# A change to a kernel

A Trainium2 kernel in Tile. Each change is traced through the code before it is run; then its result is given, and at the end why.

## The inputs

From the reference program:

~~~python
D_MODEL = 1024
BATCH = 1
SEQ = 1024
DEPTH = 1
DEC_BATCH = 8
DEC_SEQ = 1
PAST_LEN = 8192
PAGE_SIZE = 128
LRU_WIDTH = D_MODEL
LRU_BLOCKS = 16
LRU_BLOCK = LRU_WIDTH // LRU_BLOCKS
CONV_W = 4
LRU_C = 8.0
N_HEADS = 16
N_KV = 4
HEAD_DIM = D_MODEL // N_HEADS
GROUP = N_HEADS // N_KV
WINDOW = 128
Q_W = N_HEADS * HEAD_DIM
KV_W = N_KV * HEAD_DIM
N_MEM = 256
N_XHEADS = 4
XHEAD_DIM = D_MODEL // N_XHEADS
XW = N_XHEADS * XHEAD_DIM
N_BRANCH = 3
D_FF = -(-8 * D_MODEL // (3 * 256)) * 256
LN_EPS = 1e-5
ALPHA = (2 * DEPTH) ** 0.25
BETA = (8 * DEPTH) ** -0.25
COL_WIDTHS = (LRU_WIDTH, LRU_WIDTH, Q_W, KV_W, KV_W, XW, N_BRANCH * D_MODEL)
SPLIT_IDX = [int(c) for c in np.cumsum(COL_WIDTHS)[:-1]]
IN_COLS = int(sum(COL_WIDTHS))
kernel_name = "hybrid_rglru_swa_memxattn_decode_step"
_drawn_inputs = setup_inputs
def setup_inputs(seed: int = 0) -> dict:
    key = jax.random.key(seed)
    ks = iter(jax.random.split(key, 40))
    nrm = lambda shape, s=1.0: jax.random.normal(next(ks), shape, jnp.float32) * s
    L = DEPTH
    a_init = jax.random.uniform(next(ks), (L, LRU_WIDTH), jnp.float32, 0.9, 0.999)
    return {
        "x_prompt": nrm((BATCH, SEQ, D_MODEL)),
        "x_sample": nrm((DEC_BATCH, DEC_SEQ, D_MODEL)),
        "state_conv": nrm((L, DEC_BATCH, CONV_W - 1, LRU_WIDTH)),
        "state_h": nrm((L, DEC_BATCH, LRU_WIDTH)),
        "cache_win_k": nrm((L, DEC_BATCH, WINDOW, N_KV, HEAD_DIM)),
        "cache_win_v": nrm((L, DEC_BATCH, WINDOW, N_KV, HEAD_DIM)),
        "cache_mem_k": nrm((L, DEC_BATCH, N_MEM, N_XHEADS, XHEAD_DIM)),
        "cache_mem_v": nrm((L, DEC_BATCH, N_MEM, N_XHEADS, XHEAD_DIM)),
        "mem_prompt": nrm((BATCH, N_MEM, D_MODEL)),
        "w_mem_kv": nrm((L, D_MODEL, 2 * XW), D_MODEL ** -0.5),
        "w_in": nrm((L, D_MODEL, IN_COLS), D_MODEL ** -0.5),
        "b_gates": nrm((L, N_BRANCH, D_MODEL), 0.02),
        "conv_w": nrm((L, CONV_W, LRU_WIDTH), CONV_W ** -0.5),
        "conv_b": nrm((L, LRU_WIDTH), 0.02),
        "lru_wa": nrm((L, LRU_BLOCKS, LRU_BLOCK, LRU_BLOCK), LRU_BLOCK ** -0.5),
        "lru_ba": nrm((L, LRU_WIDTH), 0.02),
        "lru_wx": nrm((L, LRU_BLOCKS, LRU_BLOCK, LRU_BLOCK), LRU_BLOCK ** -0.5),
        "lru_bx": nrm((L, LRU_WIDTH), 0.02),
        "lru_lambda": jnp.log(a_init) - jnp.log1p(-a_init),
        "sinks": nrm((L, N_HEADS), 0.5),
        "w_branch": nrm((L, N_BRANCH, D_MODEL, D_MODEL), D_MODEL ** -0.5),
        "w_out": nrm((L, D_MODEL, D_MODEL), BETA * D_MODEL ** -0.5),
        "ln1_g": 1.0 + nrm((L, D_MODEL), 0.02),
        "ln1_b": nrm((L, D_MODEL), 0.02),
        "w_gate_up": nrm((L, D_MODEL, 2 * D_FF), D_MODEL ** -0.5),
        "w_down": nrm((L, D_FF, D_MODEL), BETA * D_FF ** -0.5),
        "ln2_g": 1.0 + nrm((L, D_MODEL), 0.02),
        "ln2_b": nrm((L, D_MODEL), 0.02),
    }
def setup_inputs(seed=0):
    import zlib
    import numpy as np
    out = dict(_drawn_inputs(seed))
    spreads = {}
    factors = {'b_gates': 37.608,
     'lru_ba': 8.0,
     'lru_bx': 7.369,
     'sinks': 30.685,
     'ln1_g': 2.716,
     'ln1_b': 2.797,
     'ln2_g': 7.88,
     'ln2_b': 8.752}
    for name, (base, spread) in spreads.items():
        noise = np.random.default_rng([zlib.crc32(name.encode()), seed]).standard_normal(out[name].shape)
        drawn = base * np.exp(spread * noise) if base else spread * noise
        out[name] = __import__('jax').numpy.asarray(drawn.astype(out[name].dtype))
    for name, factor in factors.items():
        out[name] = (out[name] * factor).astype(out[name].dtype)
    return out
~~~

## The kernel

This version passes the check below. Parts that the changes do not touch are left out, as marked.

~~~python
import math
from collections import deque
from contextlib import ExitStack
from functools import partial
from itertools import accumulate, chain
import concourse.bass as bass
import concourse.tile as tile
from concourse import mybir
F32 = mybir.dt.float32
F32R = mybir.dt.float32r
AF = mybir.ActivationFunctionType
ALU = mybir.AluOpType
# ... lines 13 to 28 left out
NA = 384
# ... lines 30 to 66 left out
V_BG, V_CW, V_CB, V_BA, V_BX, V_LAM = 0, 24, 56, 64, 72, 80
V_G1, V_B1, V_G2, V_B2, V_SNK, V_SNKD, V_EPS, V_N = 88, 96, 104, 112, 120, 136, 137, 138
class Builder:
# ... lines 70 to 72 left out
        self.io = io
# ... lines 74 to 87 left out
    def split_scaled(self, hi, lo, src, scale):
        nc = self.nc
        nc.scalar.mul(hi, src, scale)
        nc.vector.scalar_tensor_tensor(lo, src, scale, hi.bitcast(F32), op0=ALU.mult, op1=ALU.subtract)
# ... lines 92 to 121 left out
    def branch_rows(self, br, c):
        act = self.act.setdefault(br, [[None] * 3 for _ in range(KT)])
        t0, n = CH[c]
        for k in range(KT):
# ... lines 126 to 129 left out
            queue = self.nc.gpsimd if br != "c" and c < 2 else self.nc.sync
            queue.dma_start(lo.bitcast(F32), self.scr[br][:, k, t0:t0 + n])
# ... lines 132 to 151 left out
    def setup(self):
        nc, ctx, tc, io = self.nc, self.ctx, self.tc, self.io
        self.cst = ctx.enter_context(tc.tile_pool(name="cst", bufs=1))
# ... lines 155 to 158 left out
        self.vec = self.cst.tile([P, V_N], F32, name="vec")
        nc.vector.memset(self.ones.bitcast(F32), 1.0 / D)
        self.shift = self.cst.tile([P, P], F32R, name="shift")
        nc.vector.memset(self.shift.bitcast(F32), -1.0 / 256)
        idle = self.bank("o", "idle")[:, :P]
        for _ in range(WARM):
            nc.tensor.matmul(idle, self.ones, self.ones, start=True, stop=True)
    def load_consts(self):
        nc, io = self.nc, self.io
        nc.sync.dma_start(self.ident, io["cst"][:, 0:P])
    def zt(self, name):
        return self.z.tile([P, T], F32, tag="z", name=name, bufs=9)
    def opening(self):
        nc, io, tc = self.nc, self.io, self.tc
        for j in range(4 * len(T_ROOMS)):
            self.tp.tile([P, 4, QS], F32R, tag=f"t{j}", name=f"troom{j}", bufs=1)
        self.ts = [[None] * 7, [None] * 7]
        self.xraw, self.xt, x = {}, {}, {}
        w = {}
        def weight(u, m):
            src = io["win"][36 + 2 * u + m]
            held = u and self.t_room(4, m, f"w{u}{m}")
            for e in range(2):
                n = 512 - (u + m + e == 0) * 384
                raw = self.half_raw(src[:, e * 512:e * 512 + n], n, f"wo{u}{m}{e}")
                if u:
                    hi, lo = (a.rearrange("p k n -> p (k n)")[:, e * 512:(e + 1) * 512] for a in held)
                else:
                    hi, lo = self.half_pair(f"wo{u}{m}{e}_")
                self.split(hi[:, :n], lo[:, :n], raw[:, :n])
                if n < 512:
                    yield
                    nc.sync.dma_start(raw[:, n:], src[:, n:512])
                    self.split(hi[:, n:], lo[:, n:], raw[:, n:])
                yield [(hi[:, i:i + P], lo[:, i:i + P]) for i in range(0, 512, P)]
        def piece(q, kh, parts=(4,)):
            th, p = q // 2, q % 2
            raw = self.zt(f"x{kh}{q}")
            src = io["xQ"][kh, q]
            i = {(0, 0): 0, (1, 0): 3, (1, 1): 5}.get((kh, th))
            hi, lo = self.t_room(6 if i is None else i, p, f"t{kh}{q}")
            self.xraw[kh, th, p] = raw
            x[kh, q] = hi, lo
            if i is not None:
                self.ts[p][i] = hi, lo
            for n, k in zip(parts, accumulate(parts, initial=0)):
                cut = slice(k * QN, (k + n) * QN)
                self.x_loaded = nc.sync.dma_start(raw[:, cut], src[:, cut]).ins
                self.split(hi[:, k:k + n, :QN], lo[:, k:k + n, :QN], raw[:, cut].rearrange("p (k n) -> p k n", n=QN))
                yield
        def bank(q, u, m):
            return self.bank(("mm", "s", "t")[(2 * u + m) % 3], f"uo{u}{m}_{q}")[:, :QN]
        def rows(q, kh):
            return [tuple(a[:, k, :QN] for a in x[kh, q]) for k in range(4)]
        def gated(q, u, m, ps):
            t = self.w1.tile([P, QN], F32, tag=("p1s", "p5s")[m], name=f"uot{u}{m}_{q}", bufs=2)
            g = 2 * u + m
            nc.scalar.activation(t, ps, AF.Tanh, bias=self.hbg[:, g:g + 1], scale=0.5)
            nc.sync.dma_start(self.scr["g"][:, g, q * QN:(q + 1) * QN], t)
        def products(q, u):
            for m in range(2):
                ps = bank(q, u, m)
                self.mm3(ps, list(zip(w[u, m], rows(q, 0) + rows(q, 1))))
                gated(q, u, m, ps)
        def half(ps, kh, ws):
            for k, ((sh, sl), (xh, xl)) in enumerate(zip(ws, rows(0, kh))):
                mm = partial(nc.tensor.matmul, ps, skip_group_check=kh > 0)
                mm(sh, xh, start=kh + k == 0, stop=False)
                mm(sh, xl, start=False, stop=False)
                mm(sl, xh, start=False, stop=k == 3)
        tiles = [(u, m) for u in OPENING for m in range(2)]
        self.hbg = self.cst.tile([P, 24], F32, name="hbg")
        made = {t: weight(*t) for t in tiles}
        ps, firsts = {}, {}
        for kh in range(2):
            for n, t in enumerate(tiles):
                xs = piece(0, kh, (1, 1, 2) if kh == 0 else (2, 2)) if n == 0 else ()
                if n + kh == 0:
                    next(made[t])
                    next(xs)
                ws = next(made[t])
# ... lines 240 to 248 stand in the diff
                    gated(0, *t, ps[t])
                else:
                    firsts[t] = ws
        for q in PIECES[1:]:
            for kh in range(2):
                list(piece(q, kh))
        with tc.issue_after(self.x_loaded):
            self.load_consts()
            self.load_lru()
        for u in OPENING:
            products(PIECES[1], u)
        for p in range(2):
            self.x_sums(p)
            for u in OPENING:
                products(PIECES[2 + p], u)
    def t_room(self, i, p, name):
        at = 4 * T_ROOMS.index(i) + 2 * p
        return [self.tp.tile([P, 4, QS], F32R, tag=f"t{at + e}", name=f"{name}{x}", bufs=1) for e, x in enumerate("hl")]
    def x_keep(self, i, p, src, sign=1.0):
        hi, lo = self.t_room(i, p, f"ts{i}{p}")
        self.ts[p][i] = hi, lo
        src = src.rearrange("p (k n) -> p k n", k=4)
        split = self.split if sign > 0 else partial(self.split_scaled, scale=sign)
        split(hi[:, :, :QN], lo[:, :, :QN], src)
    def x_sums(self, p):
        nc = self.nc
        x = lambda kh, th: self.xraw[kh, th, p]
        def both(name, a, b, op=ALU.subtract):
            self.xt[name, p] = self.zt(f"{name}_{p}")
            nc.vector.tensor_tensor(self.xt[name, p], a, b, op)
            return self.xt[name, p]
        self.x_keep(1, p, both("t1", x(0, 0), x(0, 1)))
        t3 = both("t3", x(1, 1), x(0, 1))
        t2 = both("t2", t3, x(0, 0), ALU.add)
        self.x_keep(2, p, t2, -1.0)
        both("t4", t2, x(1, 0))
    def fast_load(self, u, src0, src1):
        h = D // 2
        st = {"raw": [[None, None], [None, None]], "u": u}
        def load(*halves):
            for j, e in halves:
                src = (src0, src1)[j]
                st["raw"][j][e] = self.half_raw(src[:, e * h:(e + 1) * h], h, f"ur{u}_{j}{e}")
        st["load"] = load
        return st
    def fast_quarter(self, st, i):
        nc, ((a11, a12), (a21, a22)), u = self.nc, st["raw"], st["u"]
        if i in (1, 2, 4, 5):
            src = self.ws.tile([P, D // 2], F32, tag="sum", name=f"us{u}_{i}", bufs=self.sums)
            a, b = {1: (a21, a22), 2: (st.get(1), a11), 4: (a11, a21), 5: (st.get(2), a12)}[i]
            nc.vector.tensor_add(src, a, b)
            st[i] = src
        else:
            src = {0: a11, 3: a12, 6: a22}[i]
        hi, lo = self.half_pair(f"u{u}_{i}")
        self.split(hi, lo, src)
        st["q", i] = hi, lo
    def fast_product(self, st, i, p, ts, ps, opens):
        nc = self.nc
        sh, sl = st["q", i]
        th, tl = ts[p][i]
        mm = partial(nc.tensor.matmul, ps, skip_group_check=not opens)
        for k in range(4):
            w, xh, xl = slice(k * P, (k + 1) * P), th[:, k, :QN], tl[:, k, :QN]
            mm(sh[:, w], xh, start=opens and k == 0, stop=False)
            mm(sh[:, w], xl, start=False, stop=False)
            self.last_mm = mm(sl[:, w], xh, start=False, stop=k == 3).ins
    def fast_step(self, st, i, ts, finish):
        nc, u = self.nc, st["u"]
        cols = lambda th, p: slice(HT * th + QN * p, HT * th + QN * (p + 1))
        small = lambda tag, p: self.w1.tile([P, QN], F32, tag=tag, name=f"{tag}{u}_{p}", bufs=2)
        if i == 3:
            st["za"] = self.zt(f"za{u}")
        if i == 4:
            st["zb"] = self.zt(f"zb{u}")
        for p in range(2):
            if i == 0:
                st["b", p] = self.bank("mm", f"ub{u}_{p}")[:, :QN]
            elif i == 1:
                st["d", p] = self.bank("t", f"ud{u}_{p}")[:, :QN]
            elif i == 3:
# ... lines 330 to 336 left out
            elif i == 3:
                self.last_vec = nc.vector.tensor_add(st["za"][:, cols(0, p)], c, st["s", 0, p]).ins
            elif i == 4:
                self.last_vec = nc.vector.scalar_tensor_tensor(st["zb"][:, cols(1, p)], b, -1.0, st["s", 1, p],
                                                               op0=ALU.mult, op1=ALU.subtract).ins
            elif i == 5:
# ... lines 343 to 356 left out
        nc, io, tc = self.nc, self.io, self.tc
# ... lines 358 to 398 left out
    def spill(self, z, m, name, scale):
# ... lines 400 to 402 left out
        nc.scalar.mul(hp.bitcast(F32R), zp, scale)
        nc.vector.scalar_tensor_tensor(zp.bitcast(F32R), zp, scale, hp, op0=ALU.mult, op1=ALU.subtract)
# ... lines 405 to 407 left out
        nc, io = self.nc, self.io
# ... lines 409 to 428 left out
        nc, io = self.nc, self.io
# ... lines 430 to 437 left out
        nc, io = self.nc, self.io
# ... lines 439 to 482 left out
    def mem_scores(self, h, half, q, mk):
        nc = self.nc
        out = []
        for pr in range(2):
# ... lines 487 to 496 left out
            for u in range(2):
                nc.scalar.activation(p[:, u * 256:(u + 1) * 256], s[:, u * 256:(u + 1) * 256], AF.Exp,
                                     bias=st[:, u:u + 1], scale=1.0, accum_out=st[:, 2 + u:3 + u])
# ... lines 500 to 569 left out
    def win_scores(self, kv, ops, b):
# ... lines 571 to 581 left out
        for pr in range(2):
# ... lines 583 to 588 left out
            for u in range(2):
                g = 2 * pr + u
                nc.vector.tensor_tensor_reduce(pg[g], s[:, u * 256:u * 256 + n], msk, 1.0, snk[:, g:g + 1],
                                               ALU.add, ALU.min, st[:, g:g + 1])
        for g in range(4):
            x = p[:, g, :n + 1]
            nc.scalar.activation(x, x, AF.Exp, bias=st[:, g:g + 1], scale=-1.0, accum_out=st[:, 4 + g:5 + g])
# ... lines 596 to 615 left out
    def win_values(self, kv, vs, b, pp):
# ... lines 617 to 626 left out
        for i in range(2):
            dst = self.scr["s"][:, 2 * kv + i, b * P:(b + 1) * P].rearrange("(e d) t -> d e t", e=2)
            nc.sync.dma_start(dst, ob[:, i * 256:(i + 1) * 256].rearrange("p (e t) -> p e t", e=2))
# ... lines 630 to 649 left out
    def product(self, step, br, m, c, wb, gate):
# ... lines 651 to 654 left out
        dst = self.M[m][:, t0:t0 + n]
        if step == 0:
            nc.vector.scalar_tensor_tensor(dst, t, 1.0, ps, op0=ALU.add, op1=ALU.mult)
            return
        self.last_vec = nc.vector.scalar_tensor_tensor(t, t, 1.0, ps, op0=ALU.add, op1=ALU.mult).ins
        nc.vector.tensor_add(dst, dst, t)
        if step == 2:
            hi, lo = self.hl(m, t0, n)
            self.split(hi, lo, dst)
            self.merged[m][c] = (hi, lo)
    def branch(self, step, br):
# ... lines 666 to 669 left out
        for m, c in order:
            if br == "a" and m == 0 and c:
                self.load_branch(br, c)
            elif (br, m, c) in ROWS_AT:
# ... lines 674 to 684 left out
    def lru_consts(self):
        nc = self.nc
        lam = self.vec[:, V_LAM:V_LAM + KT]
# ... lines 688 to 692 left out
        nc.vector.tensor_scalar_mul(self.nsnk, self.vec[:, V_SNK:V_SNK + 16], -1.0)
        nc.vector.tensor_scalar_mul(self.hba, self.vec[:, V_BA:V_BA + 8], 0.5)
        nc.vector.tensor_scalar_mul(self.hbx, self.vec[:, V_BX:V_BX + 8], 0.5)
        nc.vector.scalar_tensor_tensor(t, lam, -1.0, lam, op0=ALU.mult, op1=ALU.max)
        nc.scalar.activation(e, t, AF.Exp, scale=-1.0)
# ... lines 698 to 706 left out
        nc.vector.tensor_scalar(t, lam, -1.0, 0.0, op0=ALU.mult, op1=ALU.max)
        nc.vector.scalar_tensor_tensor(t, acc, 2.0, t, op0=ALU.mult, op1=ALU.add)
# ... lines 709 to 722 left out
        nc, io = self.nc, self.io
# ... lines 724 to 727 left out
    def lru(self, m, xr, yr):
        nc, io, vec = self.nc, self.io, self.vec
        col = lambda base: vec[:, base + m:base + m + 1]
# ... lines 731 to 735 left out
        nc.scalar.activation(xc, xr, AF.Identity, bias=col(V_CB), scale=cw[3])
        buf = self.scv[:, m, :, :]
        for i in (2, 1, 0):
            d = 3 - i
            stt(xc[:, d:TP], xr[:, :TP - d], cw[i], xc[:, d:TP], op0=ALU.mult, op1=ALU.add)
            stt(xc[:, TP:T], buf[:, i, :], cw[i], xc[:, TP:T], op0=ALU.mult, op1=ALU.add)
# ... lines 742 to 748 left out
        for c, (t0, n) in enumerate(THIRDS):
# ... lines 750 to 752 left out
            for j, (dst, hb) in enumerate(((a, self.hba), (ti, self.hbx))):
                ps = self.bank("o", f"g{m}_{j}_{c}")[:, :n]
                self.mm3(ps, [((wgh[:, j * P:(j + 1) * P], wgl[:, j * P:(j + 1) * P]), (xch, xcl))])
                nc.scalar.activation(dst[:, t0:t0 + n], ps, AF.Tanh, bias=hb[:, m:m + 1], scale=0.5)
                yield
        sp2, sp4n = self.sp2[:, m:m + 1], self.sp4n[:, m:m + 1]
        stt(ti, ti, 1.0, xc, op0=ALU.add, op1=ALU.mult)
        th = self.zt(f"th{m}")
        nc.scalar.activation(th, a, AF.Tanh, bias=sp2, scale=sp2)
        yield
        nc.scalar.activation(a, a, AF.Exp, bias=sp4n, scale=sp4n)
# ... lines 764 to 766 left out
        stt(th, a, 1.0, th, op0=ALU.add, op1=ALU.mult)
        yield
        stt(sq, a, 1.0, sq, op0=ALU.add, op1=ALU.mult)
        nc.gpsimd.tensor_scalar(a, th, -1.0, 1.0, op0=ALU.mult, op1=ALU.add)
        yield
        stt(ti, ti, 0.5, sq, op0=ALU.mult, op1=ALU.mult)
        yield
        nc.vector.tensor_tensor_scan(sq[:, :TP], a[:, :TP], ti[:, :TP], 0.0, op0=ALU.mult, op1=ALU.add)
# ... lines 775 to 780 left out
        nc.scalar.activation(g, yr, AF.Square, scale=GELU_A)
        yield
        stt(g, g, 1.0, yr, op0=ALU.add, op1=ALU.mult)
        nc.scalar.activation(g, g, AF.Tanh, scale=GELU_C)
        yield
        stt(g, g, 1.0, yr, op0=ALU.add, op1=ALU.mult)
        yield
        stt(g, sq, 0.5, g, op0=ALU.mult, op1=ALU.mult)
# ... lines 789 to 797 left out
    def dec_mem(self, h):
        nc, io, ph = self.nc, self.io, self.dp
# ... lines 800 to 820 left out
        for b in range(NB):
# ... lines 822 to 824 left out
            for kt in range(2):
                junk = ph.tile([P, 256], F32, tag="dj", name=f"dcj{b}_{h}_{kt}", bufs=1)
                nc.vector.scalar_tensor_tensor(junk, kk[:, kt * 256:(kt + 1) * 256], 1.0,
                                               qb[:, (b % 2) * 256:(b % 2 + 1) * 256], op0=ALU.mult, op1=ALU.mult,
# ... lines 829 to 837 left out
        nc.scalar.activation(pr, ps[:NB, :256], AF.Exp, bias=st[:NB, 0:1], scale=1.0, accum_out=st[:NB, 1:2])
# ... lines 839 to 846 left out
        for b in range(NB):
# ... lines 848 to 850 left out
            for f in range(2):
                junk = ph.tile([P, 256], F32, tag="dj", name=f"dcw{b}_{h}_{f}", bufs=1)
                nc.vector.scalar_tensor_tensor(junk, vv[:, f * 256:(f + 1) * 256], 1.0,
                                               pb[:, (b % 2) * 256:(b % 2 + 1) * 256], op0=ALU.mult, op1=ALU.mult,
# ... lines 855 to 857 left out
    def dec_heads(self, dst, src, to):
        nc = self.nc
        half = lambda r: slice(r * 64, r * 64 + 64)
        for e in range(2):
            for r in range(2):
                for j in range(2):
                    m = 4 * j + 2 * e
                    if to:
                        nc.vector.tensor_copy(dst[half(e), :, j, e, r::2].rearrange("p b i -> p i b"),
                                              src[half(r), m:m + 2, :])
                    else:
                        nc.scalar.copy(dst[half(r), m:m + 2, :], src[half(e), :, j, e, r::2].rearrange("p b i -> p i b"))
    def dec_load(self, what):
        nc, io, kd = self.nc, self.io, self.kd.rearrange("p (m b) -> p m b", b=NB)
# ... lines 872 to 883 left out
        nc, io, dp = self.nc, self.io, self.dp
# ... lines 885 to 907 left out
    def dec_win_softmax(self):
        nc, dp = self.nc, self.dp
        ps = self.bank("mm", "dst")
# ... lines 911 to 913 left out
        snk = self.vec[:, V_SNKD:V_SNKD + 1]
# ... lines 915 to 917 left out
        nc.scalar.activation(pr, ps[:, :P], AF.Exp, bias=st[:, 0:1], scale=1.0, accum_out=st[:, 1:2])
        nc.scalar.activation(st[:, 2:3], snk, AF.Exp, bias=st[:, 0:1], scale=1.0)
# ... lines 920 to 926 left out
        nc, io, dp = self.nc, self.io, self.dp
# ... lines 928 to 967 left out
    def layer_norm(self, c, r, s1, gcol, emit, name, late=False, bank="o"):
# ... lines 969 to 976 left out
            nc.scalar.activation(sq, r[m], AF.Square)
            if m:
                nc.vector.tensor_add(s2, s2, sq)
            if m % 4 == 3:
                yield
        var = self.col_mean(s2, n, f"{name}va{c}", bank)
        rs = ph.tile([P, CW], F32, tag="s2", name=f"{name}rs{c}", bufs=1)[:, :n]
        nc.scalar.activation(rs, var, AF.Sqrt, bias=self.vec[:, V_EPS:V_EPS + 1])
        if late:
            yield
        nc.vector.reciprocal(rs, rs)
        for m in range(KT):
            nc.vector.scalar_tensor_tensor(r[m], r[m], self.vec[:, gcol + m:gcol + m + 1], rs, op0=ALU.mult,
                                           op1=ALU.mult)
            emit(m, r[m])
            if m == 3:
                yield
    def norm_step(self):
        if self.norm is not None:
            with self.tc.issue_after(self.last_mm):
                next(self.norm, None)
    def norm_start(self, norm):
        self.norm = norm
        next(norm)
    def last_layer_norm(self, n, r, product, gcol, emit, view):
        nc, ph = self.nc, self.ph
        ones = self.ones.bitcast(F32)
        tile_ = lambda tag, name, bufs: view(ph.tile([P, n], F32, tag=tag, name=name, bufs=bufs))
        s1, s2 = tile_("s1", "ls1", 1), tile_("s2", "ls2", 1)
        hi, lo = (view(ph.tile([P, n], F32R, tag=f"c0{e}", name=f"c0{e}", bufs=1)) for e in "hl")
        e1, e2 = (view(self.bank("t", x)[:, :n]) for x in ("le1", "le2"))
        def account(m):
            sq = s2 if m == 0 else tile_("sq", f"lsq{m}", 2)
            nc.scalar.activation(sq, r[m], AF.Square)
            if m == 7:
                return sq
            if m == 1:
                nc.vector.tensor_add(s1, r[0], r[1])
            elif m:
                nc.vector.tensor_add(s1, s1, r[m])
            if m:
                nc.gpsimd.tensor_add(s2, s2, sq)
        for m in range(KT):
            ps = view(product(m, m < LATE))
            if m in LAST_AT:
                with self.behind_weights():
                    self.norm_step()
            if m >= LATE:
                nc.tensor.matmul(ps, self.shift, hi, start=False, stop=False)
                nc.tensor.matmul(ps, self.shift, lo, start=False, stop=True)
            nc.vector.scalar_tensor_tensor(r[m], r[m], ALPHA, ps, op0=ALU.mult, op1=ALU.add)
            if m == 1:
                s = tile_("xres", "lc0", 2)
                nc.vector.tensor_add(s, r[0], r[1])
                self.split(hi, lo, s)
            elif m == LATE - 1:
                with self.tc.issue_after(self.last_mm):
                    c0 = view(self.bank("o", "c0")[:, :n])
                    nc.tensor.matmul(c0, self.shift, hi, start=True, stop=False)
                    nc.tensor.matmul(c0, self.shift, lo, start=False, stop=True)
                for k in range(LATE):
                    nc.vector.tensor_add(r[k], c0, r[k])
                    account(k)
            elif m >= LATE:
                sq = account(m)
        nc.tensor.matmul(e1, ones, s1, start=True, stop=False)
        nc.tensor.matmul(e2, ones, s2, start=True, stop=False)
        nc.tensor.matmul(e1, ones, r[7], start=False, stop=True)
        nc.tensor.matmul(e2, ones, sq, start=False, stop=True)
        mu, rs = tile_("xres", "lmu", 2), tile_("gt", "lrs", 1)
        nc.scalar.activation(rs, e1, AF.Square)
        nc.scalar.copy(mu, e1)
        nc.vector.tensor_sub(rs, e2, rs)
        nc.scalar.activation(rs, rs, AF.Sqrt, bias=self.vec[:, V_EPS:V_EPS + 1])
        for m in (0, 3, 4, 5, 6, 7, 2):
            (nc.gpsimd if m else nc.vector).tensor_sub(r[m], r[m], mu)
        last = nc.vector.reciprocal(rs, rs).ins
        self.norm_step()
        for m in (0, 3, 4, 5, 6, 1, 7, 2):
            with self.tc.issue_after(last):
                if m == 1:
                    nc.vector.tensor_sub(r[m], r[m], mu)
                last = nc.vector.tensor_mul(r[m], r[m], rs).ins
            emit(m, r[m], self.vec[:, gcol + m:gcol + m + 1])
    def out_proj(self, merged):
        nc, io, ph = self.nc, self.io, self.ph
        self.accs = [self.acc.tile([P, T], F32, tag="acc", name=f"acc{m}", bufs=8) for m in range(KT)]
        self.norm = None
        w = [None] * KT
        for c, (t0, n) in enumerate(CH):
            s1 = ph.tile([P, CW], F32, tag="s1", name=f"o1s{c}", bufs=1)[:, :n]
            rs = []
            for m in range(KT):
                if c == 0:
                    w[m] = self.resident(io["wout"][m], KT, f"wo{m}", 0)
                ps = self.mm_res(w[m], merged, c, f"op{m}_{c}", tag=("mm", "s")[m % 2])
                if m in NORM_AT:
                    self.norm_step()
                xr = ph.tile([P, CW], F32, tag="xres", name=f"xres{m}_{c}", bufs=2)[:, :n]
                nc.sync.dma_start(xr, io["xT"][:, m, t0:t0 + n])
                nc.scalar.mul(xr, xr, ALPHA)
                r = self.accs[m][:, t0:t0 + n]
                self.last_vec = nc.vector.scalar_tensor_tensor(r, ps, 0.5, xr, op0=ALU.mult, op1=ALU.add).ins
                if m == 1:
                    nc.vector.tensor_add(s1, rs[0], r)
                elif m > 1:
                    nc.vector.tensor_add(s1, s1, r)
                rs.append(r)
                self.sum_turn(6, 4)
            def emit(m, v, t0=t0, n=n):
                hi, lo = self.hl(m, t0, n)
                nc.scalar.activation(v, v, AF.Identity, bias=self.vec[:, V_B1 + m:V_B1 + m + 1])
                self.split(hi, lo, v)
            self.norm_start(self.layer_norm(c, rs, s1, V_G1, emit, "n1"))
    def direct_units(self):
        nc, io = self.nc, self.io
        def held(src, n, name):
            out = []
            for e in range(2):
                raw = self.half_raw(src[:, e * 512:(e + 1) * 512], 512, f"{name}r{e}_")
                hi, lo = (self.tp.tile([P, HT], F32R, tag="t", name=f"{name}{x}{e}_", bufs=32)[:, :512] for x in "hl")
                self.split(hi, lo, raw)
                out += [(hi[:, i:i + P], lo[:, i:i + P]) for i in range(0, 512, P)]
            return out
        def piece(f, q, wg, wu):
            t0, n = DIRECT_AT[q]
            act = [self.hl(k, t0, n) for k in range(KT)]
            pg, pu = (self.bank(tag, f"f{x}{f}_{q}")[:, :n] for tag, x in ((("s", "t")[q % 2], "g"), ("mm", "u")))
            self.mm3(pg, list(zip(wg, act)))
            for _ in range(2):
                self.norm_step()
            t = self.w1.tile([P, 264], F32, tag="gt", name=f"ft{f}_{q}", bufs=2)[:, :n]
            nc.scalar.activation(t, pg, AF.Tanh, scale=0.5)
            nc.vector.scalar_tensor_tensor(t, t, 1.0, pg, op0=ALU.add, op1=ALU.mult)
            self.mm3(pu, list(zip(wu, act)))
            nc.vector.scalar_tensor_tensor(t, pu, 0.5, t, op0=ALU.mult, op1=ALU.mult)
            nc.sync.dma_start(self.scf[f][:, t0:t0 + n], t)
        w = {}
        for f in DIRECT:
            make = self.weights if f == 0 else held
            w[f] = [make(io["wgu"][x + f], D, f"wf{x}_{f}") for x in (0, NF)]
        self.ht = [[None] * 4 for _ in range(7)]
        for n, m, q in ((0, 0, 0), (3, 4, 0), (5, 4, 1)):
            self.ht[n] = [[self.hl(m + k, (q + 2 * p) * QN, QN) for p in range(2)] for k in range(4)]
        for q in range(4):
            for f in DIRECT:
                piece(f, q, *w[f])
            yield
    def h_sums(self, i):
        nc = self.nc
        def room(i, k):
            return tuple(self.tp.tile([P, HT], F32R, tag="t", name=f"h{i}_{k}{x}", bufs=32) for x in "hl")
        def pair(i, k, src, sign=1.0, own=None):
            hi, lo = own or room(i, k)
            self.ht[i][k] = [(hi[:, o:o + QN], lo[:, o:o + QN]) for o in (0, QN)]
            (self.split if sign > 0 else partial(self.split_scaled, scale=sign))(hi, lo, src)
        wide = lambda name, k: self.cb.tile([P, HT], F32, tag="w", name=f"{name}{k}", bufs=6)
        two = lambda a: a.rearrange("p (q n) -> p q n", q=2)
        x = lambda kh, th, k: self.accs[4 * kh + k].rearrange("p (q h n) -> p q h n", q=2, h=2)[:, :, th, :]
        if i == 2:
            self.t2 = [None] * 4
            own = [[room(i, k) for k in range(4)] for i in (2, 4)]
        for k in range(4):
            if i == 1:
                t1 = wide("t1", k)
                nc.vector.tensor_sub(two(t1), x(0, 0, k), x(0, 1, k))
                pair(1, k, t1)
            elif i == 2:
# ... lines 1145 to 1154 left out
    def unit_step(self, st, i):
        nc, f = self.nc, st["u"]
        small = lambda tag, p: self.w2.tile([P, QN], F32, tag=tag, name=f"{tag}{f}_{p}", bufs=2)
        for p in range(2):
            if i == 0:
                st["b", p] = self.bank("mm", f"fb{f}_{p}")[:, :QN]
            elif i == 1:
                st["d", p] = self.bank("t", f"fd{f}_{p}")[:, :QN]
            elif i == 3:
# ... lines 1164 to 1185 left out
            elif i == 3:
                self.last_vec = nc.vector.tensor_add(za[:, lo_], c, st["s", 0, p]).ins
            elif i == 4:
                st["zb", p] = small("zb", p)
                self.last_vec = nc.vector.scalar_tensor_tensor(st["zb", p], b, -0.5, st["s", 1, p],
                                                               op0=ALU.mult, op1=ALU.subtract).ins
            elif self.held is None:
# ... lines 1193 to 1195 left out
    def unit_end(self, st, i, p, f, za, t, b, d):
        nc, lo_, hi_ = self.nc, slice(0, QN), slice(QN, HT)
        if i == 5:
            nc.vector.tensor_add(za[:, hi_], d, st["s", 2, p])
            nc.scalar.activation(t, za, AF.Tanh, scale=0.5)
            nc.vector.scalar_tensor_tensor(t, t, 1.0, za, op0=ALU.add, op1=ALU.mult)
            nc.vector.tensor_mul(t[:, hi_], t[:, hi_], st["zb", p])
        else:
            self.last_vec = nc.vector.scalar_tensor_tensor(t[:, lo_], b, -0.5, t[:, lo_], op0=ALU.mult, op1=ALU.mult).ins
# ... lines 1205 to 1207 left out
    def sum_turn(self, period, at):
# ... lines 1209 to 1211 left out
        elif n == at and self.sum_job:
# ... lines 1213 to 1235 left out
    def row_sums(self, k, x00, x01, x10, x11, t1, t4, queue):
# ... lines 1237 to 1239 left out
        nc.vector.scalar_tensor_tensor(x00, x01, -1.0, x00, op0=ALU.mult, op1=ALU.subtract)
        nc.vector.scalar_tensor_tensor(t4, x00, -1.0, x10, op0=ALU.mult, op1=ALU.subtract)
        for i, a in ((1, t1), (4, x01), (2, x00), (6, t4)):
            queue.dma_start(self.scs[k][:, ROW_AT[i] * NA:(ROW_AT[i] + 1) * NA], a)
# ... lines 1244 to 1251 left out
        io, st = self.io, {}
# ... lines 1253 to 1290 left out
        yield
    def row_pair(self, side, k, name, src, n):
        hi, lo = (self.gd.tile([P, NA], F32R, tag=f"{side}{2 * k + e}", name=f"g{x}{name}", bufs=1)[:, :n]
                  for e, x in enumerate("hl"))
        dst = lo.bitcast(F32)
        self.nc.gpsimd.dma_start(dst.rearrange("p (q n) -> p q n", q=2) if n != NA else dst, src)
        self.row_cast = self.split(hi, lo, dst)
        return hi, lo
    def down_row(self, i, k, side):
        if i in ROW_AT:
            src = self.scs[k][:, ROW_AT[i] * NA:(ROW_AT[i] + 1) * NA]
        else:
            f, o = {0: (k, 0), 3: (k + KD, 0), 5: (k + KD, HT)}[i]
            src = self.scf[f][:, o:o + NA]
        return self.row_pair(side, k, f"{i}_{k}", src, NA)
    def last_row(self, f):
        src = self.scf[f].rearrange("p (q n) -> p q n", q=2)[:, :, NA:]
        return self.row_pair("ba"[f // KD], f % KD, f"c_{f}", src, 2 * NC)
    def kept(self, i, j, e):
        return self.gd.tile([P, DOWN_PIECES[e][1] * P], F32R, tag=f"k{i}{j}{e}", name=f"wk{i}_{j}_{e}", bufs=1)
    def down_weights(self, i, j, e):
        k0, nk = DOWN_PIECES[e]
        o, n = k0 * P, nk * P
        if i in SUM_AT:
            src = self.scw[j][:, SUM_AT[i], o:o + n]
        else:
            o += (i > 0) * KD * P
            src = self.io["wdn"][2 * j + (i == 6)][:, o:o + n]
        raw = self.half_raw(src, n, f"wd{i}_{j}_{e}r")
        if i in KEPT:
            hi = self.wpool.tile([P, D // 2], F32R, tag="qh", name=f"wd{i}_{j}_{e}h", bufs=5)
            lo = self.lows[i, j, e] = self.kept(i, j, e)
        else:
            hi, lo = self.half_pair(f"wd{i}_{j}_{e}")
        self.cast_w, self.sub_w = self.split(hi[:, :n], lo[:, :n], raw[:, :n]), self.last_sub
        return hi, lo
    def weights_of(self, kind, *at):
        if kind == "l":
            return self.last_weights(*at)
        return self.first_weights.get(at) or self.down_weights(*at)
    def behind_weights(self):
        held = ExitStack()
        held.enter_context(self.tc.issue_after(self.cast_w))
        held.enter_context(self.tc.issue_after(self.sub_w))
        return held
    def last_weights(self, m, kh, e):
        k0, nk = DOWN_PIECES[e]
        o, n = (kh * KD + k0) * P, nk * P
        raw = self.half_raw(self.io["wdn"][m][:, o:o + n], n, f"wl{m}_{kh}_{e}r")
        i = (0, 3, None, 6)[2 * (m % 2) + kh]
        if i is None:
            hi, lo = self.half_pair(f"wl{m}_{kh}_{e}")
            self.cast_w, self.sub_w = self.split(hi[:, :n], lo[:, :n], raw[:, :n]), self.last_sub
        else:
            hi, lo = self.wpool.tile([P, D // 2], F32R, tag="qh", name=f"wl{m}_{kh}_{e}h", bufs=5), self.lows[i, m // 2, e]
            self.cast_w = self.nc.scalar.copy(hi[:, :n], raw[:, :n]).ins
        return hi, lo
    def rooms(self):
        side = lambda x, ks: [(f"{x}{2 * k + e}", NA) for k in ks for e in range(2)]
        low = lambda i, js: [(f"k{i}{j}{e}", DOWN_PIECES[e][1] * P) for j in js for e in range(3)]
        for tag, n in (low(6, range(4)) + low(3, (0,)) + low(0, range(4)) + side("a", range(8, KD)) + low(3, (1, 2, 3))
                       + side("b", range(KD)) + [("pad", 64)] + side("a", range(8))):
            self.gd.tile([P, n], F32R, tag=tag, name=f"room_{tag}", bufs=1)
    def down_begin(self):
        self.norm, self.lows = None, {}
        self.rooms()
        first = partial(self.down_row, DOWN_ORDER[0])
        self.first_rows = [first(k, "a") for k in range(8)]
        self.first_weights = {(DOWN_ORDER[0], 0, e): self.down_weights(DOWN_ORDER[0], 0, e) for e in range(3)}
        with self.tc.issue_after(self.row_cast):
            self.first_weights.update({(DOWN_ORDER[0], 1, e): self.down_weights(DOWN_ORDER[0], 1, e) for e in range(3)})
            for held in self.held:
                held()
        self.first_rows += [first(k, "a") for k in range(8, KD)]
    def down(self):
        nc, io, ph = self.nc, self.io, self.ph
        at = (0, HT)
        r = [[a[:, o:o + NA] for a in self.accs] for o in at]
        act = self.first_rows
        banks = {}
        s1 = [ph.tile([P, CW], F32, tag=f"s1{x}", name=f"o2s{x}", bufs=1)[:, :NA] for x in range(2)]
        done = [[], []]
        def emit_to(dst):
            def emit(m, v, scale=1.0):
                nc.scalar.activation(v, v, AF.Identity, bias=self.vec[:, V_B2 + m:V_B2 + m + 1], scale=scale)
                nc.sync.dma_start(dst(m), v)
            return emit
        def evict(i, j, ps):
            side, m = {0: (0, 0), 3: (0, 0), 2: (1, 0), 5: (1, 0), 1: (1, 1), 4: (1, 1), 6: (0, 1)}[i]
            m += 2 * j
            dst = r[side][m]
            if i in (0, 2):
                nc.vector.scalar_tensor_tensor(dst, dst, ALPHA, ps, op0=ALU.mult, op1=ALU.add)
            elif i in (1, 6):
                nc.vector.scalar_tensor_tensor(dst, dst, ALPHA, ps, op0=ALU.mult, op1=ALU.subtract)
            elif i == 4:
                nc.vector.tensor_sub(dst, dst, ps)
            else:
                nc.vector.tensor_add(dst, dst, ps)
            if i in (3, 4, 5, 6):
                done[side].append(dst)
                if len(done[side]) == 2:
                    nc.vector.tensor_add(s1[side], *done[side])
                elif len(done[side]) > 2:
                    nc.vector.tensor_add(s1[side], s1[side], dst)
        def norm_of(side):
            emit = emit_to(lambda m: io["o_y"][:, m, at[side]:at[side] + NA])
            self.norm_start(self.layer_norm(side, r[side], s1[side], V_G2, emit, "n2", True, "t"))
        halves = [(m, 0) for m in range(EARLY)] + [(m, kh) for m in range(KT) for kh in range(m < EARLY, 2)]
        pieces = [("d", i, j) for i in DOWN_ORDER for j in range(KT // 2)] + [("l", *h) for h in halves]
        pieces = deque((*p, e) for p in pieces for e in range(len(DOWN_PIECES)))
        ready = deque()
        def fetch():
            if pieces:
                ready.append(self.weights_of(*pieces.popleft()))
            return ready
        for _ in range(2):
            fetch()
        last = [None] * NF
        for n, i in enumerate(DOWN_ORDER):
            ahead = deque(range(KD))
            nxt = [None] * KD
            for j in range(KT // 2):
                opens = i in (0, 1, 3)
                if opens:
                    tag = ("mm", "o", "mm", "mm")[j] if i == 0 else "st"[j % 2]
                    banks["b" if i == 0 else "c", j] = self.bank(tag, f"dl{i}_{j}")[:, :NA]
                ps = banks["b" if i in (0, 2, 4, 6) else "c", j]
                mm = partial(nc.tensor.matmul, ps, skip_group_check=not opens)
                for e, (k0, nk) in enumerate(DOWN_PIECES):
                    wh, wl = fetch().popleft()
                    for k in range(k0, k0 + nk):
                        w = slice((k - k0) * P, (k - k0 + 1) * P)
                        xh, xl = act[k]
                        mm(wh[:, w], xh, start=opens and k == 0, stop=False)
                        mm(wh[:, w], xl, start=False, stop=False)
                        self.last_mm = mm(wl[:, w], xh, start=False, stop=k == KD - 1).ins
                    with self.behind_weights():
                        if ahead:
                            k = ahead.popleft()
                            if i == 6:
                                last[k] = self.last_row(k)
                            else:
                                nxt[k] = self.down_row(DOWN_ORDER[n + 1], k, "ba"[n % 2])
                        if i == 6 and (j, e) in ((1, 2), (2, 2)):
                            self.norm_step()
                evict(i, j, ps)
            act = nxt
            if i == 0:
                self.last_sums()
            if i == 4:
                norm_of(1)
        later = deque(range(KD, NF))
        open_ = {}
        def half(m, kh, ps, closes):
            for e, (k0, nk) in enumerate(DOWN_PIECES):
                wh, wl = fetch().popleft()
                if later:
                    f = later.popleft()
                    with self.behind_weights():
                        last[f] = self.last_row(f)
                for k in range(k0, k0 + nk):
                    w = slice((k - k0) * P, (k - k0 + 1) * P)
                    xh, xl = last[kh * KD + k]
                    nc.tensor.matmul(ps, wh[:, w], xh, start=kh + k == 0, stop=False)
                    nc.tensor.matmul(ps, wh[:, w], xl, start=False, stop=False)
                    self.last_mm = nc.tensor.matmul(ps, wl[:, w], xh, start=False,
                                                    stop=closes and kh == 1 and k == KD - 1).ins
        for m in range(EARLY):
# ... lines 1460 to 1475 left out
        nc, tc, io = self.nc, self.tc, self.io
# ... lines 1477 to 1568 left out
class Finish:
# ... lines 1570 to 1574 left out
    def late(self, dst, ps):
        if self.b.held is not None:
            self.b.held.append(partial(self.late_now, dst, ps))
        else:
            self.late_now(dst, ps)
# ... lines 1580 to 1584 left out
    def late_now(self, dst, ps):
        nc, b = self.b.nc, self.b
        if self.kind == "gate":
            m = 2 * self.j + 1
            b.last_late = nc.scalar.activation(dst, ps, AF.Tanh, bias=b.hbg[:, m:m + 1], scale=-0.5).ins
        else:
            b.last_late = nc.scalar.mul(dst, ps, -1.0).ins
# ... lines 1592 to 1594 left out
    def done_steps(self, za, zb):
        nc, b, io, j = self.b.nc, self.b, self.b.io, self.j
        if self.kind == "gate":
            for z, m in ((za, 2 * j), (zb[:, HT:], 2 * j + 1)):
                nc.scalar.activation(z, z, AF.Tanh, bias=b.hbg[:, m:m + 1], scale=0.5)
            for e, z in enumerate((za, zb)):
                nc.sync.dma_start(b.scr["g"][:, 2 * j + e, :], z)
        elif self.kind == "lru":
            b.side[0].append(b.lru(j, za, zb))
        elif self.kind == "v":
            b.side[0].append(b.v_rows((za, zb)))
        else:
            scale = {"xq": 1.0 / 16.0, "q": 0.125, "k": 1.0}[self.kind]
            sign = -1.0 if self.kind == "q" else 1.0
            dec = {"xq": b.qdc, "q": b.qds, "k": b.kd}[self.kind]
            for e, z in enumerate((za, zb)):
                m = 2 * j + e
                nc.scalar.mul(dec[:, m * NB:(m + 1) * NB], z[:, TP:T], scale)
                if self.kind == "k":
                    nc.sync.dma_start(io["o_pwk"][:, m, :], z[:, TP - P:TP])
                b.spill(z, m, self.kind, sign * scale)
            if self.kind == "xq":
                b.side[1].append(b.dec_mem(j))
_INS = {
    "xT": (P, KT, T), "xQ": (2, 4, P, 4 * QN), "memT": (P, KT * NM), "wmk": (KT, P, D), "wmv": (8, P, D), "win": (60, P, D),
    "wbr": (24, P, D), "wout": (KT, P, D), "wgu": (2 * NF, P, D), "wdn": (KT, P, NF * P), "wlru": (KT, P, 256),
    "vec": (P, V_N), "cst": (P, P + 256), "scv": (P, KT, 3, NB), "sh": (P, KT, NB), "cwk": (NB, P, 256),
# ... lines 1622 to 1628 left out
def _pack(i):
# ... lines 1630 to 1659 left out
    o["vec"] = np.concatenate(
# ... lines 1661 to 1688 left out
def _program():
    import concourse.bacc as bacc
    nc = bacc.Bacc("TRN2", target_bir_lowering=False, num_devices=1, dynamic_dma_scratch_size=1024)
    io = {n: nc.dram_tensor(n, s, F32, kind="ExternalInput").ap() for n, s in _INS.items()}
    io.update({n: nc.dram_tensor(n, s, F32, kind="ExternalOutput").ap() for n, s in _OUTS.items()})
# ... lines 1694 to 1702 left out
~~~

## The check

Each version is built for the chip and then run in the instruction-level simulator with its race detector on. The run must end, and the outputs must be finite and agree with the reference within bounds. A version can fail by a data race, a semaphore race, a deadlock, NaN or inf, wrong values, a read of memory that it has not written, or a refusal by the build. The simulator fills memory that was never written with NaN and refuses most reads of bytes that still belong to an earlier tile. Tile gives a tile its slot at its first write; tiles of one tag take their slots in the order in which the code first writes them, while other ready work may be reordered; a deadlock over slots is found when the kernel is built.

## Change 1, to the kernel above

~~~diff
--- before.py
+++ after.py
@@ -240,9 +240,9 @@
                 list(xs)
                 if kh == 0:
                     ps[t] = bank(0, *t)
-                    if n == 3:
-                        nc.sync.dma_start(self.vec, io["vec"])
-                        nc.vector.tensor_scalar_mul(self.hbg, self.vec[:, V_BG:V_BG + 24], 0.5)
+                elif n == 1:
+                    nc.sync.dma_start(self.vec, io["vec"])
+                    nc.vector.tensor_scalar_mul(self.hbg, self.vec[:, V_BG:V_BG + 24], 0.5)
                 half(ps[t], kh, ws)
                 if kh:
                     w[t] = firsts[t] + ws
~~~

### Trace

1. The diff has one hunk, inside the `for kh in range(2)` / `for n, t in enumerate(tiles)` loops of `opening`.
   - Removed: under `kh == 0`, the `if n == 3:` block holding the load of `self.vec` and the `tensor_scalar_mul` that writes `self.hbg`.
   - Added: the same two instructions under `elif n == 1`, which pairs with `if kh == 0`, so they run at `kh == 1`, `n == 1`.
   - Touched: tiles `vec` ([P, V_N]) and `hbg` ([P, 24]), both from the `cst` pool, one sync-queue DMA and one VectorE instruction. No PSUM bank, tag, shape or index changes.

2. Does the moved block still run, and only once? At `kh == 0` the first branch is taken for every `n`, so the `elif` is never tested. At `kh == 1` it is tested for every `n` and is true only at `n == 1`. `tiles = [(u, m) for u in OPENING for m in range(2)]` has two entries per unit, so `n == 1` exists whenever `OPENING` is not empty. The block runs exactly once, and its count does not change.

3. Are the operands legal? The DMA moves `io["vec"]`, declared `(P, V_N)`, into a tile of shape `[P, V_N]`. The multiply reads `self.vec[:, V_BG:V_BG + 24]`, which is columns 0 to 23, and writes 24 columns of F32 in SBUF. Both instructions are the ones that were there before, with the same shapes, and no space is added. This closes on the declared shapes.

4. Who reads `hbg` in this function, and when first? `gated` does: `nc.scalar.activation(t, ps, AF.Tanh, bias=self.hbg[:, g:g + 1], scale=0.5)`, with `g = 2 * u + m`. In the loop it is called as `gated(0, *t, ps[t])`, within `if kh:` after `w[t] = firsts[t] + ws`. That condition has no test on `n`, so every trip with `kh == 1` calls it, `n == 0` included.

5. The old order by hand. At `kh == 0` the trips n = 0, 1, 2 open banks and run `half`; trip 3 writes `vec` and then `hbg`; no trip at `kh == 0` calls `gated`, since `if kh:` is false and `firsts[t] = ws` runs instead. The first `gated` comes at `kh == 1`, `n == 0`, after the write. The old code therefore had its writer ahead of every reader.

6. The new order by hand.
   - `kh == 0`, every n: bank, `half`, `firsts`. Neither `vec` nor `hbg` is written.
   - `kh == 1`, `n == 0`: `n == 1` is false, so nothing is written. `half` completes the sum in the bank, then `gated(0, *tiles[0], ps)` reads `hbg[:, g:g + 1]` with `g = 2 * OPENING[0]`.
   - `kh == 1`, `n == 1`: the DMA fills `vec`, the multiply writes `hbg`, `half` runs, and `gated` reads `hbg` after its write.
   - Later trips and `products(...)` all read after the write.
   So exactly one activation, that of `tiles[0]` for piece 0, precedes the writer in code order.

7. Could something else have filled `hbg` earlier? It is created by `self.hbg = self.cst.tile([P, 24], F32, name="hbg")` just above the loops, as a fresh tile. Between that line and the first `gated`, the printed instructions come from `weight`, `piece` and `half`; none names `hbg`. `setup` memsets `ones` and `shift` only, before this tile exists, and `load_consts` comes later and loads `ident`. Nothing printed writes the column first.

8. Could scheduling put the write ahead of the read? Dependencies are tracked from the access history in traced order. The read comes first, so the later multiply becomes a write-after-read against it: it must wait for the activation. Other work may move, but this pair keeps its order, so the bad read happens on every schedule. The same edge rules out a data race here, as the two accesses are ordered, only the wrong way round.

9. What does the activation meet? The tile has no first write before the read, so its bytes are unwritten, and the simulator holds NaN in them. The Trainium skill's ScalarE page states `out = func(scale * in + bias)` and that a NaN reaches a special-value result, so a NaN bias would also poison `t`, which is stored to `scr["g"]`. That is downstream of the unwritten read itself.

10. Remaining places: the PSUM groups of `half` are untouched. The sync queue gains only a later position for the `vec` load, and the other printed users of `vec` (`lru_consts`, the layer norms) come after `opening`'s loop. Neither closes or adds a fault.

11. Weighing: the one finding is certain: the first `gated` reads a bias column of `hbg` before the only instruction that writes it. The forecast is a read of never-written memory; a NaN in the gate output would only be its consequence.

Verdict before the run: it reads memory that it has not written, or goes out of bounds (chance of passing: 3 in 100).

### Result

The version read memory that it had not written, or went out of bounds.

~~~text
RuntimeError: Attempt to read data for sbuf tensor hbg_190 (id: 21) accessed memory that's uninitialized
~~~

## Trying a fix

Step 6 of the trace found this fault: the uninitialized `hbg_190` of the message is its `hbg`, read at `kh == 1`, `n == 0` by the first `gated`. A repair must write `hbg` before that call; testing `n == 0` does so and keeps the load in the second pass.

~~~diff
--- before.py
+++ after.py
@@ -241,5 +241,5 @@
                 if kh == 0:
                     ps[t] = bank(0, *t)
-                elif n == 1:
+                elif n == 0:
                     nc.sync.dma_start(self.vec, io["vec"])
                     nc.vector.tensor_scalar_mul(self.hbg, self.vec[:, V_BG:V_BG + 24], 0.5)
~~~

With `elif n == 0`, the load of `vec` and the multiply into `hbg` run once, on the first trip of the second pass, ahead of `half` and of the first `gated`. All 24 columns are then written before any bias column is read, and the activation waits for the multiply. No tile, bank or space total changes. The remaining risk is a left-out reader of `vec` earlier in the first pass, which the printed lines do not suggest. Chance of passing: 95 in 100.

The patched version passed the check.

The run confirms that `elif n == 0` cures the fault: the one write of `hbg` now precedes the first `gated`. The patched version was not run on a chip. The load and the multiply stay in the second pass, so only one trip of the postponement is given up. The run also met no earlier reader of `vec` among the left-out lines, the risk that the forecast named.

## Why change 1 failed

The deciding rule is in the code: the first `gated` needs an earlier writer of its bias column. Before the change, the write stood in the first pass, in which no trip calls `gated`, and so it preceded every such call.

A chip's output could be wrong too (not run): the skill's ScalarE page has the bias added before the function, so leftover SBUF bytes could shift the first gate piece that is stored to `scr["g"]`.

The trace in hindsight. The forecast was right, and step 6 decided it: its count of one activation ahead of the write holds, and the pass of the patched version bears it out. Step 9's claim that a NaN bias "would also poison `t`" is partly a guess: the ScalarE page makes that result a per-function constant and names NaN for exp, while `gated` uses `AF.Tanh`, and the run stopped at the read. Step 5 assumes that a trip `n == 3` exists, since `OPENING` is not printed; the pass of the first kernel, whose only printed write of `hbg` is in that trip, bears it out. Step 10 places later users of `vec` after the loop, though their call sites are partly left out, and its list of them is incomplete: `lru` and `dec_win_softmax` read `vec` too. The result settles step 7's doubt: nothing else had filled the bytes.

To carry over. When a load and the preparation of a constant are moved later within a loop nest, find the first trip that reads the constant and confirm that the new guard fires in that trip or an earlier one, ahead of the read.
